# A change to a kernel

A Trainium2 kernel in raw Bass. Each change is traced through the code before it is run; then its result is given, and at the end why.

## The inputs

From the reference program:

~~~python
D_MODEL = 1024
BATCH = 1
SEQ = 512
DEPTH = 2
GRID_W = 64
CTX_LEN = 256
N_MOD = 9
D_FF = 2816
MACARON = 0.5
A_HEADS = 8
QK_NOPE = 64
QK_ROPE = 32
V_DIM = 64
Q_RANK = 384
KV_RANK = 256
A_WIDTH = A_HEADS * V_DIM
ATTN_SCALE = 1.0 / math.sqrt(QK_NOPE + QK_ROPE)
ROPE_BASE = 10000.0
Q_BLOCK = 128
CHUNK = 128
B_GROUPS = 4
B_GROUP_CH = 128
B_WIDTH = B_GROUPS * B_GROUP_CH
OFF_KV = Q_RANK
OFF_KR = Q_RANK + KV_RANK
OFF_B = OFF_KR + QK_ROPE
IN_E = OFF_B + 2 * B_WIDTH
CONV_W = 31
LN_EPS = 1e-5
RMS_EPS = 1e-6
ALPHA = (2 * DEPTH) ** 0.25
BETA = (8 * DEPTH) ** -0.25
N_EVEN = (DEPTH + 1) // 2
N_ODD = DEPTH // 2
_first_inputs = first_inputs
_narrow_inputs = first_inputs
DEPTH_2 = 1
GLA_HEADS = 4
GLA_DK = 128
GLA_DV = 128
GLA_RANK = 16
GLA_TAU = 16.0
GLA_CHUNK = 16
DIL_PATTERNS = ((128, 1), (512, 4), (2048, 16))
DIL_GROUPS = 3
DIL_HEADS = 4
DIL_DH = 128
DIL_BLOCK = 128
N_GROUPS = 4
EXPERTS_PER_GROUP = 8
N_EXPERTS = N_GROUPS * EXPERTS_PER_GROUP
TOP_K = 2
def setup_inputs(seed=0):
    out = dict(first_inputs(seed))
    for name, value in second_inputs(seed + 1).items():
        if name != "x":
            out[name + "_2"] = value
    return out
def setup_inputs(seed=0):
    import zlib
    import numpy as np
    out = dict(_drawn_inputs(seed))
    spreads = {}
    factors = {'gla_out_norm_g_2': 3.579,
     'dil_q_norm_g_2': 8.0,
     'dil_k_norm_g_2': 8.0,
     'b_branch_gate_2': 8.0,
     'b_router_group_2': 6.793,
     'b_router_expert_2': 6.36,
     'norm2_g_2': 2.827}
    for name, (base, spread) in spreads.items():
        noise = np.random.default_rng([zlib.crc32(name.encode()), seed]).standard_normal(out[name].shape)
        drawn = base * np.exp(spread * noise) if base else spread * noise
        out[name] = jnp.asarray(drawn.astype(out[name].dtype))
    for name, factor in factors.items():
        out[name] = (out[name] * factor).astype(out[name].dtype)
    return out
~~~

## The kernel

This version passes the check below. Parts that the changes do not touch are left out, as marked.

~~~python
import math
from contextlib import ExitStack
import concourse.bass as bass
from concourse import mybir
P = 128
ACT = mybir.ActivationFunctionType
ALU = mybir.AluOpType
AXX = mybir.AxisListType.X
F32 = mybir.dt.float32
F32R = mybir.dt.float32r
U32 = mybir.dt.uint32
I32 = mybir.dt.int32
D = 1024
KD = D // P
S = 512
C = 256
# ... lines 17 to 25 left out
HEADS = 8
# ... lines 27 to 34 left out
GC = 16
# ... lines 36 to 38 left out
EXPERTS = 32
# ... lines 40 to 44 left out
BLOCK = 32
# ... lines 46 to 58 left out
    def sem(self, name):
        s = self.nc.alloc_semaphore(name)
        self.stage_sems.append(s)
        return s
# ... lines 63 to 159 left out
def span(at, n):
    return slice(at, at + n) if isinstance(at, int) else bass.ds(at, n)
# ... lines 162 to 180 left out
        kk = 2 * (r - KD)
# ... lines 182 to 218 left out
        at = (1 - r % 2) * D + (r // 2) * 256 + i * 512
# ... lines 220 to 251 left out
def load_and_modulate(k, chosen, gate_rows):
    nc, a, W = k.nc, k.a, k.weights
    NT = T0 // P
    with ExitStack() as st:
        sb = lambda n, shape, dt=F32: st.enter_context(nc.sbuf_tensor(n, shape, dt))
# ... lines 257 to 260 left out
        sem = lambda n: k.sem(f"ld_{n}")
        s_x = [sem(f"tokens{i}") for i in range(NT // 2)]
# ... lines 263 to 265 left out
        s_hi, s_lo, s_done, s_xt, s_xa, s_xd, s_row, s_gate, s_cols, s_ch, s_pad, s_fold = (
# ... lines 267 to 270 left out
        half = lambda r: k.PS[r // 2][:, 512 * (r % 2):512 * (r % 2) + 512]
# ... lines 272 to 279 left out
        def _(sp):
            for name in FIRST:
                sp.dma_start(vec[COLUMN[name]:COLUMN[name] + KD, 0, :], k.flat[name]).then_inc(s_first, 16)
            sp.dma_start(k.ident[:], a["k_ident"]).then_inc(s_con, 16)
# ... lines 284 to 287 left out
        def _(pool):
# ... lines 289 to 305 left out
            for i in range(0, P, BLOCK):
                pool.tensor_copy(k.fold[i:i + BLOCK, :], k.ident[i:i + BLOCK, i:i + BLOCK]).then_inc(s_fold, 1)
        @block.tensor
        def _(pe):
            def turn_vectors(c, at):
                return pe.transpose(half(6)[:, at:at + P], vec[:, c, :], k.ident[:])
            def turn_tokens(j):
# ... lines 313 to 319 left out
                ins.then_inc(s_xt, 1)
# ... lines 321 to 331 left out
            pe.transpose(half(6)[:, 512 - 2 * KD:512], vec[0:2 * KD, 0, :], k.ident[0:2 * KD, 0:2 * KD]).then_inc(s_vt, 1)
# ... lines 333 to 359 left out
            pe.wait_ge(s_fold, P // BLOCK)
        @block.scalar
        def _(act):
# ... lines 363 to 373 left out
            for j in range(0, 2 * NT, 2):
                act.wait_ge(s_xt, j + 1)
# ... lines 376 to 386 left out
        def _(dve):
# ... lines 388 to 403 left out
            for j in range(1, 2 * NT, 2):
                dve.wait_ge(s_xt, j + 1)
# ... lines 406 to 430 left out
        for at, width in halves:
# ... lines 432 to 452 left out
def ffn_stage(k, name, l, s, idx, segments, extra=None, norm=None, gate=None):
# ... lines 454 to 459 left out
    with ExitStack() as st:
        sb = lambda n, shape, dt: st.enter_context(nc.sbuf_tensor(f"{name}_{n}", shape, dt))
# ... lines 462 to 465 left out
        sem = lambda n: k.sem(f"{name}_{n}")
# ... lines 467 to 473 left out
        if extra:
            acc, turned = sb("modulation_acc", [P, conds, 256], F32), sb("modulation_turned", [P, conds, 256], F32)
            sums = ColumnSums(k, sem, sb("partial_sums", [P, conds, 2 * (FGS + 1) * A, P // BLOCK], F32), conds, turned)
# ... lines 477 to 552 left out
        def _(act):
# ... lines 554 to 574 left out
            def normed(kk):
                if norm:
                    act.wait_ge(s_nrm, kk + 1)
                    act.activation(k.X[:, kk, 0:T], k.X[:, kk, 0:T], ACT.Identity, scale=norm[0](kk), bias=norm[1](kk)).then_inc(s_xn, 1)
# ... lines 579 to 589 left out
        def _(dve):
# ... lines 591 to 634 left out
            dve.sem_inc(s_add, CREDIT)
            def scaled(kk):
                if norm:
                    dve.tensor_tensor(k.X[:, kk, 0:T], k.X[:, kk, 0:T], k.rstd[:, 0:T], ALU.mult).then_inc(s_nrm, 1)
# ... lines 639 to 660 left out
            if gate:
                dve.wait_ge(s_gcol, 1)
                finish_modulation(dve, lambda ins: chained(dve, s_ch, n, ins), mod, cols, k.b_mod(l), idx + 2, idx + 3, conds)
                dve.sem_inc(s_gate, 1)
# ... lines 665 to 677 left out
        self.sem = {n: [k.sem(f"norm_{n}{u}") for u in range(2)] for n in STEPS}
# ... lines 679 to 683 left out
        sb = lambda n: st.enter_context(k.nc.sbuf_tensor(f"{name}_{n}", [P, KD], F32))
        self.k, self.ledger, self.gain, self.shift, self.source = k, ledger, *columns, k.X
        self.h_hi, self.h_lo = operand
        self.R, self.ssq, self.sq, self.z = bufs
        self.A, self.B, self.AG, self.AB = (sb(n) for n in ("scale", "shift", "alpha_gain", "alpha_shift"))
# ... lines 689 to 731 left out
        R = self.R[:, self.half(u)]
# ... lines 733 to 735 left out
        self.inc(act.activation(R, R, ACT.Exp, scale=-0.5), "root", u)
# ... lines 737 to 773 left out
        at = self.half(u)
# ... lines 775 to 800 left out
class Modulated(Boundary):
# ... lines 802 to 804 left out
    def columns(self, dve):
        link = lambda ins: chained(dve, self.ledger.chain, self.ledger.n, ins)
        j = 24 * self.idx
        shift, scale = self.mod[:, 0, j:j + 8], self.mod[:, 0, j + 8:j + 16]
# ... lines 809 to 816 left out
        dve.sem_inc(self.ledger.cols, 1)
class Activated(Boundary):
# ... lines 819 to 828 left out
        for kk in range(KD):
# ... lines 830 to 840 left out
    def columns(self, dve):
        dve.sem_inc(self.ledger.cols, 1)
# ... lines 843 to 849 left out
        z, of = self.z[:, kk % 4, :], dict(scale=self.gain[:, kk:kk + 1], bias=self.shift[:, kk:kk + 1])
# ... lines 851 to 854 left out
        at = self.half(u)
        self.inc(dve.tensor_tensor(self.h_lo[:, kk, at], self.z[:, kk % 4, :], self.h_hi[:, kk, at].bitcast(F32), ALU.subtract), "lo", u)
class Twice(Boundary):
# ... lines 858 to 860 left out
    def columns(self, dve):
        dve.sem_inc(self.ledger.cols, 1)
# ... lines 863 to 878 left out
        for kk in range(KD):
# ... lines 880 to 896 left out
        at = self.half(u)
# ... lines 898 to 901 left out
        for kk in range(KD):
# ... lines 903 to 936 left out
        sem = lambda n: k.sem(f"{name}_{n}")
# ... lines 938 to 1104 left out
        before = sum(extras_of(n, self.extra)[:c])
# ... lines 1106 to 1152 left out
        sem = lambda n: k.sem(f"{name}_{n}")
# ... lines 1154 to 1188 left out
        for kk in range(KD):
# ... lines 1190 to 1217 left out
class Convolution(Opening):
# ... lines 1219 to 1222 left out
        sem = lambda n: k.sem(f"{name}_{n}")
        self.s_hi, self.s_lo, self.s_tile, self.s_gate, self.s_value, self.s_edges = (
            sem("weights_hi"), sem("weights_lo"), sem("tiles"), sem("gates"), sem("values"), sem("edges"))
        self.s_spread, self.s_diag, self.s_tap, self.s_acc, self.s_out = (
            sem("tap_columns"), sem("diagonals"), sem("taps"), sem("sums"), sem("convolved"))
# ... lines 1228 to 1279 left out
    def shifts(self, eng, m, which):
# ... lines 1281 to 1284 left out
        for b, j in which:
            eng.dma_start(self.shifted[m % 3][b][j * BLOCK:(j + 1) * BLOCK, 0:width],
                          self.Y[b * BLOCK:(b + 1) * BLOCK, m, j:j + width]).then_inc(self.s_shift[m % 3], 16)
    def dve_columns(self, dve):
        first = COLUMN["o_w_dw"]
        of_taps = self.k.col[:, first:first + STACK * MAX_GROUPS * KD].rearrange("p (g j m) -> p j m g", j=STACK, m=KD)
        for b in range(STACK):
            for j in range(STACK):
                dve.tensor_copy(self.columns[j * BLOCK:(j + 1) * BLOCK, :, b, :], of_taps[b * BLOCK:(b + 1) * BLOCK, j, :, :]).then_inc(self.s_spread, 1)
    def pool_taps(self, pool, m):
        if m == 0:
            pool.wait_ge(self.s_spread, STACK * STACK)
# ... lines 1297 to 1345 left out
        for kk in range(0, 4):
# ... lines 1347 to 1350 left out
        for kk in range(4, 8):
# ... lines 1352 to 1405 left out
        sem = lambda n: k.sem(f"{name}_{n}")
# ... lines 1407 to 1414 left out
        at = SLOT * (2, 0, 1)[c]
# ... lines 1416 to 1453 left out
        sem = lambda n: k.sem(f"{name}_{n}")
# ... lines 1455 to 1471 left out
    for kk in range(KD):
# ... lines 1473 to 1479 left out
    for kk in range(KD):
# ... lines 1481 to 1507 left out
        for kk in range(KD):
# ... lines 1509 to 1515 left out
        for kk in range(KD):
# ... lines 1517 to 1520 left out
        for kk in range(KD):
# ... lines 1522 to 1525 left out
        for kk in range(KD):
            nb.act_square(act, 1, kk)
        nb.act_root(act, 1)
        for kk in range(KD):
# ... lines 1530 to 1580 left out
        for kk in range(KD):
# ... lines 1582 to 1585 left out
        for kk in range(KD):
# ... lines 1587 to 1590 left out
        for kk in range(KD):
# ... lines 1592 to 1594 left out
        for kk in range(KD):
            nb.act_square_again(act, 1, kk)
        nb.act_root(act, 1, 1)
        for kk in range(KD):
# ... lines 1599 to 1602 left out
        for kk in range(KD):
# ... lines 1604 to 1607 left out
        for kk in range(4):
# ... lines 1609 to 1617 left out
        for kk in range(KD):
# ... lines 1619 to 1623 left out
        self.nb, self.following, self.after, self.order = nb, following, after, [list(range(KD))] * 2
# ... lines 1625 to 1642 left out
        for kk in range(KD):
# ... lines 1644 to 1646 left out
        for kk in range(KD):
# ... lines 1648 to 1650 left out
        for kk in range(KD):
# ... lines 1652 to 1655 left out
        for kk in range(KD):
            nb.act_hi(act, 1, kk)
    def dve(self, dve):
        nb, after = self.nb, self.after
        nb.dve_last_sum(dve, 0, self.order[0])
        nb.dve_last_sum(dve, 1, self.order[1])
        for kk in range(KD):
# ... lines 1663 to 1679 left out
def trunk(k, room, operand, gates):
    nc, W = k.nc, k.weights
    with ExitStack() as st:
        sb = lambda n, shape, dt=F32: st.enter_context(nc.sbuf_tensor(f"trunk_{n}", shape, dt))
# ... lines 1684 to 1689 left out
        norm_bufs = sb("rstd", [P, S]), k.x_sum[:, S:S + HALF], k.X[:, :, S:S + HALF], sb("scaled", [P, 4, HALF])
        ledger = Ledger(k)
        at = [W.taken]
# ... lines 1693 to 1705 left out
        n11.idle.update(mean=5, lo=(4, 0))
# ... lines 1707 to 1723 left out
        one = base(Ffn(k, st, "f01", 0, 1, 2, MOD_IN_F01, bufs, at[-1], partials[0]))
        two = base(Ffn(k, st, "f10", 1, 0, 0, MOD_IN_F10, bufs, at[-1], partials[1]))
# ... lines 1726 to 1825 left out
        def _(dve):
            for stage in (one, two, three):
                dve.sem_inc(stage.s_add, stage.CREDIT)
# ... lines 1829 to 1866 left out
    before = k.X[:, 0, 0:T] if m == 1 else k.x_sum[:, 0:T]
# ... lines 1868 to 1871 left out
class InputNorm:
    def __init__(self, k, st, segments, z, squares, idx):
        sb = lambda n, shape: st.enter_context(k.nc.sbuf_tensor(f"n00_{n}", shape, F32))
        self.k, self.segments, self.z, self.idx = k, segments, z, idx
        self.sq, self.ssq, self.R = *squares, sb("rstd", [P, T0])
        self.A, self.B = sb("scale", [P, 2, KD]), sb("shift", [P, 2, KD])
        self.AG, self.AB = sb("alpha_gain", [P, KD]), sb("alpha_shift", [P, KD])
        sem = lambda n: k.sem(f"n00_{n}")
# ... lines 1880 to 1890 left out
        for at, n in halves:
# ... lines 1892 to 1894 left out
        for kk in range(KD):
# ... lines 1896 to 1903 left out
    def act(self, act):
        act.preload_act_table_set(LOG_EXP)
        for kk in range(KD):
# ... lines 1907 to 1914 left out
        act.activation(self.R[:], self.R[:], ACT.Exp, scale=-0.5).then_inc(self.s_root, 1)
    def act_hi(self, act, x_hi, done):
        act.wait_ge(self.s_cols, 1)
        for i, (which, at, n, kk) in enumerate(self.steps()):
            act.wait_ge(self.s_z, i + 1)
            act.activation(x_hi[:, kk, at:at + n], self.z[:, kk % 2, at:at + n], ACT.Identity, bias=self.B[:, which, kk:kk + 1]).then_inc(done, 1)
    def dve_columns(self, dve):
# ... lines 1922 to 1932 left out
        dve.sem_inc(self.s_cols, 1)
    def dve_centre(self, dve):
        dve.wait_ge(self.s_mean, 1)
        for kk in range(KD):
            dve.scalar_tensor_tensor(self.k.X[:, kk, :], self.mu, -1.0 / D, self.k.X[:, kk, :], ALU.mult, ALU.add).then_inc(self.s_cen, 1)
# ... lines 1938 to 1940 left out
        dve.tensor_scalar(self.R[:], self.var, 1.0 / D, LN_EPS, ALU.mult, ALU.add).then_inc(self.s_rs, 1)
# ... lines 1942 to 1945 left out
        of = lambda m: self.sq[:, m % 2, S:T0]
        dve.tensor_tensor(self.ssq, of(0) if kk == 1 else self.ssq, of(kk), ALU.add).then_inc(self.s_acc, 1)
    def dve_scale(self, dve, i):
        which, at, n, kk = self.steps()[i]
# ... lines 1950 to 1954 left out
        for i, (which, at, n, kk) in enumerate(self.steps()):
# ... lines 1956 to 1965 left out
        for kk in range(KD):
# ... lines 1967 to 1972 left out
        sb = lambda n, shape: st.enter_context(k.nc.sbuf_tensor(f"{name}_{n}", shape, F32R))
# ... lines 1974 to 2065 left out
        x_hi, x_lo, at = self.rhs[source]
# ... lines 2067 to 2090 left out
        sem = lambda n: k.sem(f"{name}_{n}")
# ... lines 2092 to 2236 left out
        for kk in range(kt):
# ... lines 2238 to 2252 left out
        for kk in range(KD):
# ... lines 2254 to 2257 left out
def even_mixer(k, room):
    nc, a = k.nc, k.a
    BOTH = [(0, 0, S), (1, S, C)]
    with ExitStack() as st:
        sb = lambda n, shape: st.enter_context(nc.sbuf_tensor(n, shape, F32))
# ... lines 2263 to 2276 left out
        with ExitStack() as inner:
# ... lines 2278 to 2289 left out
            def norm_job(x, squares, rstd, kt, n, width, gain, after):
# ... lines 2291 to 2299 left out
                def scale(dve, bank, s):
# ... lines 2301 to 2355 left out
        sb = lambda n, shape: outer.enter_context(nc.sbuf_tensor(n, shape, F32))
# ... lines 2357 to 2363 left out
def even_heads(k, QT, KT, V, AB, CQ, CKV, KR, UT, VT, WS, BS, rope, swap, loaded):
    nc, a = k.nc, k.a
    QUAD = HEADS // 2
    with ExitStack() as st:
        sb = lambda n, shape: st.enter_context(nc.sbuf_tensor(n, shape, F32))
# ... lines 2369 to 2458 left out
def latent_attention(k, QT, KT, V, AB, P_hi, P_lo):
# ... lines 2460 to 2462 left out
    with ExitStack() as st:
        sb = lambda n, shape: st.enter_context(nc.sbuf_tensor(n, shape, F32))
        probs, low_buf = sb("att_probs", [P, 8, T0]), sb("att_low_part", [P, 2, S])
        mx, neg, rs, ri = sb("mx", [P, 8]), sb("neg", [P, 8]), sb("rs", [P, 8]), sb("ri", [P, 8])
        sem = lambda n: k.sem(f"att_{n}")
# ... lines 2468 to 2565 left out
        def _(act):
# ... lines 2567 to 2573 left out
            def norm(n):
                act.wait_ge(s_ri, n + 1)
                act.activation(Pr(n), Pr(n), ACT.Copy, scale=ri[:, n % 8:n % 8 + 1]).then_inc(s_pa, 1)
# ... lines 2577 to 2605 left out
        R, OG = (room[:, at:at + GH * S].rearrange("p (h t) -> p h t", h=GH) for at in (0, GH * S))
# ... lines 2607 to 2631 left out
def to_rows(x):
    return x[:].rearrange("p h t -> p (h t)")
# ... lines 2634 to 2639 left out
        self.one = sb("decay_of_chunk", [P, N])
        self.before = {g: sb(f"decay_before_in_{g}", [P, N]) for g in self.LEVELS}
# ... lines 2642 to 2650 left out
        one = cut(self.one, 2)
# ... lines 2652 to 2663 left out
    def of(self, x, h, g, u):
        part = x[:, h * NCH:(h + 1) * NCH].rearrange("p (n u c) -> p n u c", u=2, c=g)[:, :, u, :]
        return part.unsqueeze(3).broadcast_to([P, NCH // (2 * g), g, GC])
    def every(self, x, h):
        return x[:, h * NCH:(h + 1) * NCH].unsqueeze(2).broadcast_to([P, NCH, GC])
def linear_attention(k, operand, R, OG, tail):
    nc, a = k.nc, k.a
    with ExitStack() as st:
        sb = lambda n, shape: st.enter_context(nc.sbuf_tensor(n, shape, F32))
# ... lines 2673 to 2681 left out
        with ExitStack() as inner:
# ... lines 2683 to 2730 left out
            def levels(h):
                def dve_part(dve, bank, s):
# ... lines 2733 to 2740 left out
                    for g, q, kk in ((2, q_pair, k_pair), (4, q_quad, k_quad)):
                        tokens = lambda x: x.rearrange("p (n c i) -> p n c i", c=g, i=GC)
# ... lines 2743 to 2760 left out
class ScanTail:
# ... lines 2762 to 2768 left out
    def act_log(self, act, t):
        act.wait_ge(self.s_sum, ST if t >= 2 else t + 1)
        act.activation(self.rs(t), self.sums(t).rearrange("p (h t) -> p h t", t=P), ACT.Ln, scale=1.0 / P, bias=self.k.rms_eps[:]).then_inc(self.s_ln, 1)
    def act_root(self, act, t):
        act.wait_ge(self.s_ln, t + 1)
        act.activation(self.rs(t), self.rs(t), ACT.Exp, scale=-0.5).then_inc(self.s_exp, 1)
# ... lines 2775 to 2791 left out
def gla_scan(k, parts, V, of_tile, masks, R, OG, tail):
# ... lines 2793 to 2795 left out
    with ExitStack() as st:
        sb = lambda n, shape: st.enter_context(nc.sbuf_tensor(f"gs_{n}", shape, F32))
# ... lines 2798 to 2800 left out
        sem = lambda n: k.sem(f"gs_{n}")
# ... lines 2802 to 2807 left out
        TURN = k.PS[3][:, 512:1024]
# ... lines 2809 to 2869 left out
        def _(act):
            def turned(t):
                act.wait_ge(s_turn, t + 1)
                act.activation(KET[:, t, :], TURN, ACT.Copy).then_inc(s_ket, 1)
# ... lines 2874 to 2919 left out
def dilated_projection(k, operand, dil, tail):
    nc, a = k.nc, k.a
    w = a["w_in_2"][0]
    with ExitStack() as st:
        sb = lambda n, shape: st.enter_context(nc.sbuf_tensor(n, shape, F32))
# ... lines 2925 to 2967 left out
        def norm(i, g, m, dst, gain, projected):
# ... lines 2969 to 2979 left out
            def scale(dve, bank, s):
# ... lines 2981 to 3000 left out
def dilated_scores(k, dil, shared, OA):
# ... lines 3002 to 3007 left out
    with ExitStack() as st:
        sb = lambda n, shape: st.enter_context(nc.sbuf_tensor(n, shape, F32))
# ... lines 3010 to 3012 left out
        sem = lambda n: k.sem(f"ds_{n}")
# ... lines 3014 to 3112 left out
        def _(act):
# ... lines 3114 to 3132 left out
            act.activation(rqs[:], k.PS[3][:, 512:512 + GROUPS * GH * ST], ACT.Ln, scale=1.0 / P, bias=k.rms_eps[:]).then_inc(s_root, 1)
            act.wait_ge(s_root, 1)
            act.activation(rqs[:], rqs[:], ACT.Exp, scale=-0.5).then_inc(s_root, 1)
# ... lines 3136 to 3148 left out
        sb = lambda n, shape: st.enter_context(nc.sbuf_tensor(n, shape, F32))
# ... lines 3150 to 3173 left out
        product_stage(k, "merge", jobs, used=[0], parts=parts, ahead=26, behind=5)
EMPTY = 1 << 15
# ... lines 3176 to 3181 stand in the diff
        sb = lambda n, shape, dt=F32: st.enter_context(nc.sbuf_tensor(n, shape, dt))
        XR = sb("x_rows", [P, ST, D])
        gates = sb("gates", [P, 2, ST])
        pairs = sb("pairs", [P, 1], I32)
        HR = sb("rt_h_rows", [P, ST, D])
        ids, tokens = sb("slot_ids", [P, ROUNDS * QUADS * SETS], U32), sb("slot_tokens", [P, ROUNDS * QUADS * SETS], U32)
# ... lines 3188 to 3193 left out
        k.raw = [room[:, c, :] for c in (8, 9)] + [k.weights.ring[:, (base + c) % SLOTS, :] for c in range(SLOTS)] + \
            [room[:, c, :] for c in range(8)] + [to_rows(MX)[:, SLOT * c:SLOT * c + SLOT] for c in (0, 1)]
        k.raw_landed = [k.sem(f"ex_raw_landed{c}") for c in range(ROOM)]
        k.gathered = [k.sem(f"ex_gathered{i}") for i in range(SETS)]
        project_and_route(k, MX, XR, HR, operands, gates, pairs, ids, tokens)
        experts(k, XR, HR, last_rows, pairs, ids, tokens, gates, out)
QUADS, QUAD, SETS, ROUNDS = EXPERTS // 4, 4, 3, 6
PHASES, ROOM = 6, 16
CHUNKS = PHASES * QUAD
def load_expert_chunk(k, sp, u, c, first):
    f, j = divmod(c, QUAD)
    if f >= 4:
        src = k.a["w_down_2"][0].rearrange("e (p k) n -> p e k n", p=P)[:, span(first + j, 1), 2 * (f % 2):2 * (f % 2) + 2, :]
    else:
        w = k.a["w_gate_2" if f < 2 else "w_up_2"][0]
        src = w.rearrange("e (p k) n -> p e k n", p=P)[:, span(first + j, 1), 4 * (f % 2):4 * (f % 2) + 4, :]
    slot = (CHUNKS * u + c) % ROOM
    sp.dma_start(k.raw[slot], src.rearrange("p e k n -> p (e k n)")).then_inc(k.raw_landed[slot], 16)
def project_and_route(k, MX, XR, HR, operands, gates, pairs, ids, tokens):
# ... lines 3213 to 3215 left out
    with ExitStack() as st:
        sb = lambda n, shape, dt=F32: st.enter_context(nc.sbuf_tensor(n, shape, dt))
# ... lines 3218 to 3220 left out
        before, eid, gid = sb("rt_before", [P, P]), sb("rt_expert_ids", [P, EXPERTS]), sb("rt_gid", [P, EXPERTS])
        LT, lg = sb("rt_logits_t", [P, S]), sb("rt_logits", [P, ST, LG])
        rstd = sb("rt_rstd", [P, ST])
        GL, EL = sb("rt_group_logits", [P, ST, EG]), sb("rt_expert_logits", [P, ST, EXPERTS])
        top, topi, gi = sb("rt_top", [P, ST, 8]), sb("rt_topi", [P, ST, 8], U32), sb("rt_group", [P, ST, 8], U32)
# ... lines 3226 to 3230 left out
        NB = ROUNDS * SETS
# ... lines 3232 to 3234 left out
        first_lane, lanes, quad = sb("rt_first_lane", [P, EXPERTS]), sb("rt_lanes", [P, 2 * ST]), sb("rt_quad", [P, 2 * ST, QUADS])
        lane, idv = sb("rt_lane", [P, P]), sb("rt_id_values", [P, 2 * ST])
        at_slot = k.X[:, :, S:S + P]
        id_row = to_rows(XR)[:, 0:2 * ST * QUADS * NB].rearrange("p (j c) -> p j c", j=2 * ST)
# ... lines 3239 to 3241 left out
        s_whi, s_wlo, s_xhi, s_xlo, s_out, s_add, s_xg, s_sq, s_sum, s_ss, s_var, s_root, s_rt = (
            sem("w_hi"), sem("w_lo"), sem("x_hi"), sem("x_lo"), sem("projected"), sem("added"), sem("gained"), sem("squared"),
            sem("square_sum"), sem("sums"), sem("variance"), sem("log"), sem("root"))
        s_ld, s_lt, s_t, s_ca, s_lg, s_ch, s_act, s_rk, s_rows, s_iota, s_gn, s_slot, s_ids = (
            sem("load"), sem("logits_t"), sem("turned"), sem("rows_copied"), sem("logits"), sem("chain"), sem("act"), sem("ranks"),
            sem("rows"), sem("iota"), sem("gates"), sem("at_slot"), sem("slot_ids"))
        s_earlier, s_tokens, s_go = sem("earlier"), sem("tokens"), sem("go")
# ... lines 3249 to 3252 left out
        TURN = lambda j: k.PS[2][:, 512 * (j % 2):512 * (j % 2) + 512]
# ... lines 3254 to 3258 left out
        def _(sp):
# ... lines 3260 to 3275 left out
            for t in range(ST):
                sp.wait_ge(s_ca, 2 * t + 2)
                sp.dma_start(k.rows_dram[t * P:(t + 1) * P, :], HR[:, t, :]).then_inc(s_rows, 16)
            sp.wait_ge(s_rows, 16 * ST)
        @block.tensor
        def _(pe):
            def logits(m):
                if m == 0:
                    pe.wait_ge(s_ld, 16 * 7)
                pe.wait_ge(s_xg, m + 1)
# ... lines 3286 to 3313 left out
            for t in range(ST):
                ins = pe.transpose(LGT[:, 64 * t:64 * t + LG], LT[0:LG, t * P:(t + 1) * P], k.ident[0:LG, 0:LG])
            ins.then_inc(s_lg, 1)
            for j in range(2 * ST):
                t, half = divmod(j, 2)
                if j >= 2:
                    pe.wait_ge(s_ca, j - 1)
                for c in range(4):
                    ins = pe.transpose(TURN(j)[:, c * P:(c + 1) * P], MX[:, 4 * half + c, t * P:(t + 1) * P], k.ident[:])
# ... lines 3323 to 3336 left out
        def _(act):
# ... lines 3338 to 3352 left out
            for m in range(KD):
                act.wait_ge(s_add, m + 1)
                act.activation(MX[:, m, :], k.X[:, m, 0:S], ACT.Copy, scale=gain(m)).then_inc(s_xg, 1)
# ... lines 3356 to 3359 left out
            act.activation(rstd[:], rstd[:], ACT.Ln).then_inc(s_root, 1)
            act.wait_ge(s_root, 1)
            act.activation(rstd[:], rstd[:], ACT.Exp, scale=-0.5).then_inc(s_rt, 1)
            act.wait_ge(s_rt, 1)
# ... lines 3364 to 3371 stand in the diff
            ins.then_inc(s_act, 1)
            act.wait_ge(s_gn, 2)
            act.activation(ex[:], ex[:], ACT.Exp).then_inc(s_act, 1)
        @block.vector
        def _(dve):
# ... lines 3377 to 3402 left out
            dve.tensor_scalar(rstd[:], SUMS, 1.0 / D, RMS_EPS, ALU.mult, ALU.add).then_inc(s_var, 1)
# ... lines 3404 to 3407 left out
            link(dve.tensor_tensor(lg[:], logits[:, :, 0:LG], rstd[:].unsqueeze(2).broadcast_to([P, ST, LG]), ALU.mult))
# ... lines 3409 to 3458 left out
            link(dve.scalar_tensor_tensor(locs[:], blk[:], -float(BLOCK), locs[:], ALU.mult, ALU.add))
            link(dve.tensor_tensor(ge[:], ge[:], by_block(idv[:]), ALU.mult))
            for half in range(2):
# ... lines 3462 to 3464 left out
                for j in range(half * ST, half * ST + ST):
                    ins = dve.tensor_tensor(id_row[:, j, :].rearrange("p (r q s) -> p r q s", r=ROUNDS, q=QUADS),
                                            quad[:, j, :].unsqueeze(1).unsqueeze(3).broadcast_to([P, ROUNDS, QUADS, SETS]),
                                            ge[:, j, :].rearrange("p (r s) -> p r s", r=ROUNDS).unsqueeze(2).broadcast_to([P, ROUNDS, QUADS, SETS]),
# ... lines 3469 to 3478 left out
            for i in range(1, ROUNDS):
                ins = dve.tensor_scalar(pf[:, i:i + 1], cmax[:], float(BLOCK * SETS * i), None, ALU.is_gt)
# ... lines 3481 to 3483 left out
            link(dve.tensor_scalar(cmax[:], cmax[:], float(QUADS // 2), -float(QUADS // 2), ALU.mult, ALU.add))
            link(dve.tensor_copy(pairs[:], cmax[:]))
            dve.wait_ge(s_ids, 1)
            link(dve.tensor_scalar(idsf[:], IDS, float(EMPTY), None, ALU.add))
            link(dve.tensor_copy(ids[:], idsf[:]))
            dve.tensor_scalar(tokens[:], ids[:], EMPTY + S - 1, None, ALU.bitwise_and).then_inc(s_tokens, 1)
        @block.gpsimd
        def _(pool):
            pool.iota(lane[:], pattern=[[1, P]], base=0, channel_multiplier=0, allow_small_or_imprecise_dtypes=True).then_inc(s_iota, 1)
            pool.iota(idv[:], pattern=[[S, 2], [P, ST]], base=-EMPTY, channel_multiplier=1, allow_small_or_imprecise_dtypes=True).then_inc(s_iota, 1)
            pool.iota(starts[:], pattern=[[BLOCK, NB]], base=0, channel_multiplier=0, allow_small_or_imprecise_dtypes=True).then_inc(s_iota, 1)
            pool.iota(ends[:], pattern=[[BLOCK, NB]], base=BLOCK, channel_multiplier=0, allow_small_or_imprecise_dtypes=True).then_inc(s_iota, 1)
            pool.iota(first_lane[:], pattern=[[0, QUADS], [BLOCK, QUAD]], base=0, channel_multiplier=0,
# ... lines 3497 to 3504 left out
            for s in range(SETS):
                pool.sem_inc(s_go, 1)
                pool.indirect_dma_start(out=HR[:, s, :], out_offset=None, in_=k.rows_dram,
                                        in_offset=bass.IndirectOffsetOnAxis(ap=tokens[:, s:s + 1], axis=0),
                                        bounds_check=S - 1, oob_is_err=False).then_inc(k.gathered[s], 16)
def experts(k, XR, HR, last_rows, pairs, ids, tokens, gates, out):
    nc = k.nc
    raw, landed = k.raw, k.raw_landed
# ... lines 3513 to 3521 stand in the diff
        block_of = lambda x, f: x[:, f // 2, P * (f % 2):P * (f % 2) + P]
        by_row = lambda x: x.rearrange("p (q a b) -> p a b q", a=2, b=2)
        by_block = lambda x: x.rearrange("p a (b q) -> p a b q", b=2)
        YS = sb("y_slots", [P, SETS, D])
        sem = lambda n: k.sem(f"ex_{n}")
        s_first, s_set, s_xt, s_xc, s_silu, s_he, s_ht, s_hc, s_ya, s_yb = (
# ... lines 3528 to 3534 stand in the diff
        s_yhi, s_ylo, s_1, s_2, s_own, s_sum, s_store = (
            sem("y_hi"), sem("y_lo"), sem("first_choice"), sem("second_choice"), sem("last_rows"), sem("sums"), sem("stored"))
# ... lines 3537 to 3539 left out
        y_hi = lambda s: last_rows[:, (8, 9, 0)[s], 0:D]
        y_lo = lambda s: last_rows[:, (8, 9, 0)[s], D:2 * D]
# ... lines 3542 to 3546 left out
        C = [k.PS[3][:, 0:512], k.PS[3][:, 512:]]
        last_round = lambda eng: eng.value_load(pairs[0:1, 0:1], min_val=0, max_val=(ROUNDS - 1) * QUADS // 2)
        LAST = QUADS // 2 - 1
        of = lambda p, u, per, n: 2 * per * p + per * u + n
        @block.sync
        def _(sp):
            def phase_done(p, u, f):
                if f % 2:
                    sp.wait_ge(s_set, of(p, u, 9, 3 * (f // 2) + 3))
                else:
                    sp.wait_ge(s_first, of(p, u, 3, f // 2 + 1))
            def loads(p, u, phases=PHASES):
                for f in range(phases):
                    phase_done(p, u, f)
                    for j in range(QUAD):
                        if f < 2:
                            load_expert_chunk(k, sp, u, QUAD * (f + 4) + j, 8 * (p % 4) + 4 * u)
                        elif u == 0:
                            load_expert_chunk(k, sp, 1, QUAD * (f - 2) + j, 8 * (p % 4) + 4)
                        else:
                            load_expert_chunk(k, sp, 0, QUAD * (f - 2) + j, 8 * ((p + 1) % 4))
# ... lines 3568 to 3570 left out
            for s in range(SETS):
                sp.wait_ge(s_xg[s], 16)
# ... lines 3573 to 3586 left out
            for t in range(ST):
                sp.wait_ge(s_sum, 2 * t + 2)
                sp.dma_start(rows[:, t, :], XR[:, t, :]).then_inc(s_store, 16)
            sp.wait_ge(s_store, 16 * ST)
# ... lines 3591 to 3605 stand in the diff
                pool.tensor_copy(id_now[u][:], ids[:, span(of(p, u, SETS, 0), SETS)]).then_inc(s_id, 1)
                pool.wait_ge(s_id, of(p, u, 1, 1))
                for s in range(SETS):
                    pool.wait_ge(s_ya, of(p, u, SETS, SETS + s + 1))
                    pool.wait_ge(s_yb, of(p, u, SETS, SETS + s + 1))
                    pool.sem_inc(s_go, 1)
                    pool.indirect_dma_start(out=k.expert_out, out_offset=bass.IndirectOffsetOnAxis(ap=id_now[u][:, s:s + 1], axis=0),
# ... lines 3613 to 3618 stand in the diff
            pool.iota(lanes, pattern=[[1, S]], base=0, channel_multiplier=0, allow_small_or_imprecise_dtypes=True).then_inc(s_lane, 1)
            pool.wait_ge(s_clear, 3)
            for s in range(SETS):
                pool.sem_inc(s_go, 1)
                pool.indirect_dma_start(out=k.expert_out, out_offset=bass.IndirectOffsetOnAxis(ap=id_last[:, s:s + 1], axis=0),
                                        in_=YS[:, s, :], in_offset=None, bounds_check=2 * S - 1, oob_is_err=False).then_inc(s_ys[s], 16)
            pool.wait_ge(s_gd, 16)
            for s in range(SETS):
                pool.sem_inc(s_go, 1)
# ... lines 3628 to 3633 stand in the diff
                    scatter(p, u)
            for i in range(1, LAST):
                for u in range(2):
# ... lines 3637 to 3641 left out
                pool.wait_ge(s_ys[s], of(n, 0, 16, 32))
            pool.sem_inc(s_landed, 1)
# ... lines 3644 to 3649 stand in the diff
            def hidden_out(s, p, u):
                act.wait_ge(s_ht, of(p, u, SETS, s + 1))
                act.activation(HT(s), C[s % 2].rearrange("p (a c) -> p a c", a=2), ACT.Copy).then_inc(s_hc, 1)
            def rows_left(s, p, u):
                act.wait_ge(s_set, of(p, u, 9, 6 + s + 1))
                act.wait_ge(s_ys[s], of(p, u, 16, 16))
                act.activation(YS[:, s, 0:512], Y(s)[:, 0:512], ACT.Copy).then_inc(s_ya, 1)
            def rows_of_x(j):
                act.wait_ge(s_xr, j + 1)
                act.activation(XR[:, j // 2, 512 * (j % 2):512 * (j % 2) + 512], C[(j + 1) % 2], ACT.Copy).then_inc(s_xra, 1)
            def rows_hi(s, p):
                act.wait_ge(s_set, of(p, 1, 9, 6 + s + 1))
                for at in (0, 512):
                    act.activation(y_hi(s)[:, at:at + 512], Y(s)[:, at:at + 512], ACT.Copy, scale=gate_last[:, s:s + 1]).then_inc(s_yhi, 1)
# ... lines 3664 to 3689 left out
            unit(n, 0)
            unit(n, 1, last=True)
# ... lines 3692 to 3701 stand in the diff
                dve.tensor_tensor(by_block(HE(s)), by_block(HE(s)), by_row(U(s)), ALU.mult).then_inc(s_he, 1)
            def rows_right(s, p, u):
                dve.wait_ge(s_set, of(p, u, 9, 6 + s + 1))
# ... lines 3705 to 3712 left out
            def add_chosen(t):
                dve.wait_ge(s_xra, 2 * t + 2)
                dve.wait_ge(s_y[t], 16)
                for c, done in ((0, s_1), (1, s_2)):
                    if c:
                        dve.wait_ge(s_1, t + 1)
                    dve.scalar_tensor_tensor(XR[:, t, :], taken(t)[:, c, :], gates[:, c, t:t + 1], XR[:, t, :], ALU.mult, ALU.add).then_inc(done, 1)
            def unit(p, u, last=False):
# ... lines 3721 to 3732 stand in the diff
                unit(p, 0)
                unit(p, 1)
# ... lines 3735 to 3738 left out
            dve.tensor_copy(token_last[:], tokens[:, span(of(n, 1, SETS, 0), SETS)]).then_inc(s_token, 1)
# ... lines 3740 to 3751 left out
            for t in range(ST):
                dve.wait_ge(s_2, t + 1)
                for half in range(2):
                    at = slice(512 * half, 512 * half + 512)
                    dve.wait_ge(s_own, 2 * t + half + 1)
# ... lines 3757 to 3767 stand in the diff
                for c in range(4):
                    ins = pe.transpose(C[(j + 1) % 2][:, c * P:(c + 1) * P], k.X[:, 4 * half + c, t * P:(t + 1) * P], k.ident[:])
                ins.then_inc(s_xr, 1)
            def turn_h(s, p, u):
                pe.wait_ge(s_he, of(p, u, SETS, s + 1))
                for f in range(4):
                    ins = pe.transpose(C[s % 2][:, f * P:(f + 1) * P], block_of(HE(s), f), k.ident[:])
                ins.then_inc(s_ht, 1)
            def side_by_side(out, s, x, f, u, at, start, stop):
                for j in range(QUAD):
                    lanes = slice(BLOCK * j, BLOCK * (j + 1))
                    ins = pe.matmul(out[lanes], x[:, lanes], raw[(CHUNKS * u + QUAD * f + j) % ROOM][:, at:at + 512], start=start, stop=stop)
                return ins
            def phase(f, s, p, u):
                if s == 0:
                    for j in range(QUAD):
                        n = CHUNKS * u + QUAD * f + j
                        pe.wait_ge(landed[n % ROOM], 48 * p + 16 * (n // ROOM + 1))
                if f < 4:
                    for i in range(4):
                        kk = 4 * (f % 2) + i
                        ins = side_by_side(G(s) if f < 2 else U(s), s, XT[:, s, kk, :], f, u, 512 * i, kk == 0, kk == KD - 1)
# ... lines 3790 to 3794 left out
                if f % 2:
                    ins.then_inc(s_set, 1)
# ... lines 3797 to 3803 stand in the diff
                for s in range(SETS):
                    phase(1, s, p, u)
# ... lines 3806 to 3813 left out
                def between(j):
                    if last:
# ... lines 3816 to 3825 stand in the diff
                pe.wait_ge(s_hc, of(p, u, SETS, 2))
                between(0)
# ... lines 3828 to 3840 left out
            def own(t, sets):
                for half in range(2):
# ... lines 3843 to 3848 left out
                                            stop=s == SETS - 1 and part is y_lo)
                    if SETS - 1 in sets:
# ... lines 3851 to 3858 stand in the diff
                unit(p, 0)
                unit(p, 1)
            for i in range(1, LAST):
# ... lines 3862 to 3866 left out
            pe.wait_ge(s_xra, 2 * ST)
# ... lines 3868 to 3880 left out
def build(nc, a, out, stop=None):
# ... lines 3882 to 3894 left out
    with ExitStack() as st:
        sb = lambda n, shape, dt=F32: st.enter_context(nc.sbuf_tensor(n, shape, dt))
        k.ident, k.ones = sb("ident", [P, P]), sb("ones", [P, P])
        k.fold = sb("fold", [P, BLOCK])
# ... lines 3899 to 3907 left out
        k.PS = [st.enter_context(nc.psum_tensor(f"banks{i}", [P, 1024], F32)) for i in range(4)]
# ... lines 3909 to 3912 left out
        BOTH = [(0, 0, S), (1, S, C)]
# ... lines 3914 to 3976 left out
~~~

## The check

Each version is built for the chip and then run in the instruction-level simulator with its race detector on. The run must end, and the outputs must be finite and agree with the reference within bounds. A version can fail by a data race, a semaphore race, a deadlock, NaN or inf, wrong values, a read of memory that it has not written, or a refusal by the build. The simulator fills memory that was never written with NaN and refuses most reads of bytes that still belong to an earlier tile. The race detector takes semaphore waits and drains, with what follows from them, as order. Queue order serves between TensorE's matmuls and transposes, except in the row-tile case below; on another engine it does not order a compute instruction's write after an earlier compute instruction's read, whatever the distance. It also counts as data races, when nothing orders them, two engines on one PSUM bank and 32-partition quadrant, reads included; two matmuls from different row tiles of one tiling mode into one bank and quadrant; and two Pool instructions in which different Q7 cores both read or both write the same 16 partitions, the cores being counted from each operand's start partition. A wait on an engine's compute instruction covers its earlier compute instructions. Most reads of SBUF or PSUM bytes last written under another tensor's name are refused, padding included.

## Change 1, to the kernel above

~~~diff
--- before.py
+++ after.py
@@ -3176,6 +3176,7 @@
 def mixture(k, MX, out):
     nc, a = k.nc, k.a
     k.rows_dram = nc.dram_tensor("normed_rows", (S, D), F32).ap()
+    k.slots_dram = nc.dram_tensor("slots_tokens", (P, ROUNDS * QUADS * SETS), U32).ap()
     k.expert_out = nc.dram_tensor("expert_outputs", (2 * S, D), F32).ap()
     k.gates_dram = nc.dram_tensor("chosen_gates", (2 * S, 1), F32).ap()
     with ExitStack() as st:
@@ -3364,8 +3365,7 @@
             for j in range(2 * ST):
                 t, half = divmod(j, 2)
                 act.wait_ge(s_t, j + 1)
-                act.activation(HR[:, t, :].rearrange("p (b k a) -> p b k a", b=KD, k=KD)[:, :, 4 * half:4 * half + 4, :],
-                               TURN(j).rearrange("p (k a b) -> p b k a", k=4, b=KD), ACT.Copy, scale=rstd[:, t:t + 1]).then_inc(s_ca, 1)
+                act.activation(HR[:, t, 512 * half:512 * half + 512], TURN(j), ACT.Copy, scale=rstd[:, t:t + 1]).then_inc(s_ca, 1)
             act.wait_ge(s_gn, 1)
             for t in range(ST):
                 ins = act.activation(eg[:, t, :], GL[:, t, 0:NG], ACT.Exp, bias=neg[:, t:t + 1], accum_out=gs[:, t:t + 1])
@@ -3513,9 +3513,14 @@
     with ExitStack() as st:
         sb = lambda n, shape, dt=F32: st.enter_context(nc.sbuf_tensor(n, shape, dt))
         id_now = [sb(f"ids_now{i}", [P, SETS], U32) for i in range(2)]
-        token_now = [sb(f"tokens_now{i}", [P, SETS], U32) for i in range(2)]
+        quarter_now = [sb(f"quarters_now{i}", [P, QUAD, SETS], U32) for i in range(2)]
+        quarters = to_rows(XR)[:, SETS * KD * P:SETS * KD * P + QUAD * ROUNDS * QUADS * SETS].bitcast(U32).rearrange("p (j c) -> p j c", j=QUAD)
+        quarter_of = sb("quarter_of", [P, 1])
+        quarter_rows = k.rows_dram.rearrange("s (q w) -> (s q) w", q=4)
         id_last, token_last, gate_last = sb("ids_last", [P, SETS], U32), sb("tokens_last", [P, SETS]), sb("gates_last", [P, SETS])
         XG = HR[:, 0:SETS, :]
+        XQ = lambda s, j: XG[:, s, D // 4 * j:D // 4 * j + D // 4]
+        EVERY_EIGHTH = lambda s, kk: XG[:, s, :].rearrange("p (c b) -> p b c", b=KD)[:, kk, :]
         XT = to_rows(XR)[:, 0:SETS * KD * P].rearrange("p (s k c) -> p s k c", s=SETS, k=KD)
         HE = lambda s: k.X[:, 2 * s:2 * s + 2, S:]
         HT = lambda s: HR[:, SETS, DE * s:DE * s + DE].rearrange("p (a c) -> p a c", a=2) if s < 2 else k.X[:, 6:8, S:]
@@ -3528,7 +3533,8 @@
             sem("first_half"), sem("set_done"), sem("x_turned"), sem("x_copied"), sem("silu"), sem("hidden"),
             sem("h_turned"), sem("h_copied"), sem("y_left"), sem("y_right"))
         s_xg, s_ys = k.gathered, [sem(f"scattered{i}") for i in range(SETS)]
-        s_tok, s_id, s_go, s_xr, s_xra = sem("tokens_now"), sem("ids_now"), sem("go"), sem("x_rows"), sem("x_rows_act")
+        s_tok, s_id, s_go, s_xr, s_xra = sem("quarters_now"), sem("ids_now"), sem("go"), sem("x_rows"), sem("x_rows_act")
+        s_put, s_spread, s_lane_of, s_quarters = sem("tokens_put_away"), sem("tokens_spread"), sem("quarter_of"), sem("quarters")
         s_y = [sem(f"chosen{t}") for t in range(ST)]
         s_landed, s_gd, s_gate, s_clear, s_lane, s_token, s_hot = (
             sem("rows_landed"), sem("gates_stored"), sem("gates_last"), sem("last_ids"), sem("lanes"), sem("last_token"), sem("last_hot"))
@@ -3591,15 +3597,16 @@
         @block.gpsimd
         def _(pool):
             def gather(p, u):
-                pool.wait_ge(s_xt, of(p, u, 6, 6))
+                pool.wait_ge(s_xc, of(p, u, 12, 12))
                 b = (u + 1) % 2
-                pool.tensor_copy(token_now[b][:], tokens[:, span(of(p, u, SETS, SETS), SETS)]).then_inc(s_tok, 1)
+                pool.tensor_copy(quarter_now[b][:], quarters[:, :, span(of(p, u, SETS, SETS), SETS)]).then_inc(s_tok, 1)
                 pool.wait_ge(s_tok, of(p, u, 1, 1))
                 for s in range(SETS):
-                    pool.sem_inc(s_go, 1)
-                    pool.indirect_dma_start(out=XG[:, s, :], out_offset=None, in_=k.rows_dram,
-                                            in_offset=bass.IndirectOffsetOnAxis(ap=token_now[b][:, s:s + 1], axis=0),
-                                            bounds_check=S - 1, oob_is_err=False).then_inc(s_xg[s], 16)
+                    for j in range(QUAD):
+                        pool.sem_inc(s_go, 1)
+                        pool.indirect_dma_start(out=XQ(s, j), out_offset=None, in_=quarter_rows,
+                                                in_offset=bass.IndirectOffsetOnAxis(ap=quarter_now[b][:, j, s:s + 1], axis=0),
+                                                bounds_check=4 * S - 1, oob_is_err=False).then_inc(s_xg[s], 16)
             def scatter(p, u):
                 for s in range(SETS):
                     pool.wait_ge(s_ys[s], of(p, u, 16, 16))
@@ -3613,6 +3620,9 @@
                                             in_=YS[:, s, :], in_offset=None, bounds_check=2 * S - 1, oob_is_err=False).then_inc(s_ys[s], 16)
             first = last_round(pool)
             n = first + LAST
+            for q in range(4):
+                pool.memset(quarter_of[32 * q:32 * q + 32, :], float(q)).then_inc(s_lane_of, 1)
+            pool.wait_ge(s_lane_of, 4)
             pool.tensor_copy(id_last[:], ids[:, span(of(n, 1, SETS, 0), SETS)]).then_inc(s_clear, 1)
             pool.memset(gate_last[:], 0.0).then_inc(s_clear, 1)
             pool.memset(YS[:], 0.0).then_inc(s_clear, 1)
@@ -3628,6 +3638,7 @@
                 pool.indirect_dma_start(out=gate_last[:, s:s + 1], out_offset=None, in_=k.gates_dram,
                                         in_offset=bass.IndirectOffsetOnAxis(ap=id_last[:, s:s + 1], axis=0),
                                         bounds_check=2 * S - 1, oob_is_err=False).then_inc(s_gate, 16)
+            pool.wait_ge(s_quarters, 1)
             with pool.Fori(0, first + 1) as p:
                 for u in range(2):
                     gather(p, u)
@@ -3644,6 +3655,11 @@
         @block.scalar
         def _(act):
             act.sem_inc(s_ya, SETS)
+            act.dma_start(k.slots_dram, tokens[:]).then_inc(s_put, 16)
+            act.wait_ge(s_put, 16)
+            for j in range(QUAD):
+                for q in range(4):
+                    act.dma_start(quarters[32 * q:32 * q + 32, j, :], k.slots_dram[BLOCK * j:BLOCK * (j + 1), :]).then_inc(s_spread, 16)
             def silu(s, p, u):
                 act.wait_ge(s_set, of(p, u, 9, s + 1))
                 act.activation(by_block(HE(s)), by_row(G(s)), ACT.Silu).then_inc(s_silu, 1)
@@ -3692,10 +3708,15 @@
         @block.vector
         def _(dve):
             dve.sem_inc(s_yb, SETS)
-            def x_out(i, p, u):
-                dve.wait_ge(s_xt, of(p, u, 6, i + 1))
+            def x_out(i):
+                dve.wait_ge(s_xt, i + 1)
                 s, half = i % SETS, i // SETS
-                dve.tensor_copy(XT[:, s, 4 * half:4 * half + 4, :].rearrange("p k c -> p (k c)"), C[(i + 1) % 2]).then_inc(s_xc, 1)
+                dve.tensor_copy(XT[:, s, 4 * half:4 * half + 4, :].rearrange("p k c -> p (k c)"), C[(i + 1) % 2]).then_inc(s_xc, 2)
+            def turn_quarters(s, p, u):
+                dve.wait_ge(s_set, of(p, u, 9, 3 + s + 1))
+                dve.wait_ge(s_xg[s], of(p, u, 64, 64 + 16))
+                for j in range(QUAD):
+                    dve.transpose(XT[:, s, :, BLOCK * j:BLOCK * (j + 1)], XQ(s, j).rearrange("p (c k) -> p k c", k=KD)).then_inc(s_xc, 1)
             def hidden(s, p, u):
                 dve.wait_ge(s_silu, of(p, u, SETS, s + 1))
                 dve.wait_ge(s_set, of(p, u, 9, 3 + s + 1))
@@ -3721,12 +3742,15 @@
                 for s in range(SETS):
                     hidden(s, p, u)
                 if not last:
-                    for i in range(6):
-                        x_out(i, p, u + 1)
+                    for s in range(SETS):
+                        turn_quarters(s, p, u)
                     for s in range(SETS):
                         rows_right(s, p, u)
             for i in range(6):
-                x_out(i, 0, 0)
+                x_out(i)
+            dve.wait_ge(s_lane_of, 4)
+            dve.wait_ge(s_spread, 256)
+            dve.tensor_scalar(quarters, quarters, 4.0, quarter_of[:], ALU.mult, ALU.add).then_inc(s_quarters, 1)
             first = last_round(dve)
             n = first + LAST
             with dve.Fori(0, first + 1) as p:
@@ -3757,11 +3781,11 @@
                     dve.tensor_tensor(XR[:, t, at], OWN(t)[:, at], XR[:, t, at], ALU.add).then_inc(s_sum, 1)
         @block.tensor
         def _(pe):
-            def turn_x(i, p, u):
+            def turn_x(i):
                 s, half = i % SETS, i // SETS
-                pe.wait_ge(s_xg[s], of(p, u, 16, 16))
+                pe.wait_ge(s_xg[s], 16)
                 for c in range(4):
-                    ins = pe.transpose(C[(i + 1) % 2][:, c * P:(c + 1) * P], XG[:, s, (4 * half + c) * P:(4 * half + c + 1) * P], k.ident[:])
+                    ins = pe.transpose(C[(i + 1) % 2][:, c * P:(c + 1) * P], EVERY_EIGHTH(s, 4 * half + c), k.ident[:])
                 ins.then_inc(s_xt, 1)
             def turn_rows(j):
                 t, half = divmod(j, 2)
@@ -3797,7 +3821,7 @@
                 elif s == SETS - 1:
                     ins.then_inc(s_first, 1)
             def unit(p, u, last=False):
-                pe.wait_ge(s_xc, of(p, u, 6, 6))
+                pe.wait_ge(s_xc, of(p, u, 12, 12))
                 for s in range(SETS):
                     pe.wait_ge(s_ya, of(p, u, SETS, s + 1))
                     phase(0, s, p, u)
@@ -3816,10 +3840,6 @@
                         if j >= 2:
                             pe.wait_ge(s_xra, j - 1)
                         turn_rows(j)
-                    elif j < 6:
-                        if j >= 2:
-                            pe.wait_ge(s_xc, of(p, u, 6, 6 + j - 1))
-                        turn_x(j, p, u + 1)
                 pe.wait_ge(s_hc, of(p, u, SETS, 1))
                 phase(4, 0, p, u)
                 turn_h(2, p, u)
@@ -3851,8 +3871,8 @@
                         ins.then_inc(s_own, 1)
             for i in range(6):
                 if i >= 2:
-                    pe.wait_ge(s_xc, i - 1)
-                turn_x(i, 0, 0)
+                    pe.wait_ge(s_xc, 2 * i - 2)
+                turn_x(i)
             first = last_round(pe)
             n = first + LAST
             with pe.Fori(0, first + 1) as p:
~~~

### Trace

1. Hunks in order.
   - `k.slots_dram`: a new DRAM tensor [128, 144] U32.
   - The `HR` copy now keeps feature order instead of permuting.
   - `token_now` becomes `quarter_now` [P, 4, 3]. `quarters` is placed in XR, and `quarter_of`, `quarter_rows`, `XQ` and `EVERY_EIGHTH` are new.
   - Four new semaphores.
   - Pool: `gather` issues 12 quarter DMAs, `quarter_of` memsets are added, and there is a wait on `s_quarters`.
   - ACT: tokens go to DRAM and return as 16 DMAs.
   - DVE: `x_out` only at the start (+2 each), then `turn_quarters` (+1 each), plus one `tensor_scalar`.
   - PE: `turn_x` only at the start; `unit` waits on counts of 12; the in-unit turns are removed.

2. Does the feature order agree with the weights? They are loaded as `"e (p k) n -> p e k n"`, so chunk kk, partition c holds feature 8c+kk. Before, column b*128+16k+a of HR held feature 128k+8a+b = 8(16k+a)+b. Now HR is natural, and `EVERY_EIGHTH(s, kk)` picks columns 8c+kk, c = 0..127. The PE transpose gives XT[c, s, kk, slot] = h[8c+kk]. `rows_dram` is written from HR, so it is natural too. Consistent.

3. Does the quarter path give the same XT?
   - The DMA puts slots row 32j+i at `quarters[32q+i, j, :]`. `tensor_scalar` makes it 4*token+q.
   - `quarter_rows` row 4t+q is columns 256q..256q+255 of token t. So XQ(s,j)[32q+i, 8c+k] = h[slot 32j+i][256q+8c+k].
   - The view `"p (c k) -> p k c"` has eight 32-column blocks. Transposing each 32x32 block gives [32q+c, k, i], which is feature 8(32q+c)+k at slot 32j+i.
   - The destination `XT[:, s, :, 32j:32j+32]` is [P, 8, 32] with step 128. All 128 slots are covered for j = 0..3. The values match step 2.

4. Empty slots: tokens keep bit 32768, so the index is at least 131072, above `4 * S - 1` = 2047, and the row is skipped. The fp32 arithmetic is far below 2^24, hence exact. Stale bytes in the skipped rows are from HR itself, all of which ACT wrote (t = 0..3, both halves), so they are finite and carry the same name.

5. Where does `quarters` lie? XT ends at 3*8*128 = 3072, and quarters takes 4*6*8*3 = 576 more, up to 3648 of XR's 4096. `id_row` used 8*8*18 = 1152 columns in the earlier stage, below 3072. The bitcast stays inside tensor XR. ACT later writes XR row 3 in `rows_of_x(6)` and `(7)`. Could that hit a last gather's read of quarters? The Pool copy is waited through `s_tok` before its DMA; then follow s_xg, DVE, s_xc, PE `unit`, s_xr, ACT. Ordered. The definition of `lanes` is among the lines left out, so its place cannot be compared with columns 3072..3647.

6. Who writes quarters first? ACT sends tokens to DRAM, waits `s_put` 16, then issues 4*4 = 16 DMAs at 16 each: 256. DVE waits `s_spread` 256, the full total, as the Trainium skill's DMA page demands for completion. The 16 destinations are disjoint. `quarter_of` comes from four Pool memsets, 4 increments, and both Pool and DVE wait for 4. The memsets start at 0, 32, 64 and 96 and cover disjoint partitions. DVE increments `s_quarters`, and Pool waits for it before its first gather. Tokens were written in the previous block; Pool reads `ids` at the top of this one the same way, across the block end.

7. Counts for `s_xc`. Start: 6*2 = 12. PE before turn i waits 2i-2; for i = 2 that is 2, x_out(0) done, freeing C[1]; for i = 5 it is 8, x_out(3) done, freeing C[0]. Each non-last unit adds 3*4 = 12. `of(p,u,12,12)` is 24p+12u+12: 12 at (0,0), 24 at (0,1), 36 at (1,0). All increments come from DVE, in order.

8. Counts for `s_xg[s]`. The initial gather gives 16, then 4*16 = 64 per gather. `turn_quarters(s,p,u)` waits 128p+64u+80: 80 at (0,0), 144 at (0,1), 208 at (1,0). Four DMAs share a semaphore, but only their full total is waited, and the next gather is issued only after `s_xc`. The SP wait for 16 can be met only by the initial load, since no gather starts before it. Closed.

9. Overwrites. Does a gather overwrite XG still being read? It waits `s_xc` for 12 of its unit. At (0,0) that follows all PE turns through s_xt; later it follows all DVE transposes themselves. Does `turn_quarters` overwrite XT under matmuls? It waits `s_set` at 18p+9u+3+s+1, phase 3 of set s; XT is used in phases 0..3 only. `quarter_now[b]` is rewritten two gathers later, after DVE has waited for its old DMAs.

10. Does removing the in-unit PE turns remove needed order? turn_h(2) reuses C[0] and keeps its `s_hc` wait of 1; `between(0)` in the last unit, which writes C[1], stays behind `s_hc` 2. G and U for the next unit sit behind `s_xc`, which DVE raises after its three `hidden` calls. At the first unit, `s_xc` 12 covers both C banks. Remaining Y-bank waits are in unchanged or omitted lines.

11. Can it lock? Pool gather(p,u) needs s_xc for unit (p,u), already raised in the previous unit. DVE `turn_quarters` needs that gather and PE's phase 3; PE's phase 3 does not wait for `turn_quarters` of the same unit. `rows_right` follows and releases the scatter, which comes after the gather. At the start DVE's x_outs need only PE and the initial gather. No cycle in the printed lines. An omitted wait using old `s_xt` or `s_xg` counts cannot be ruled out.

12. Legality. The skill allows 32x32 VectorE transposes SBUF to SBUF; both dimensions divide by 32. It does not say whether fp32 or a 3-D view is accepted. DVE reads 1-stride-8 data at element-aligned addresses. PE reading with step 8 in SBUF is a plain free-dimension step. `tensor_scalar` takes a [P,1] fp32 pointer with U32 streams, which DVE converts. ACT DMAs do not cast. Added SBUF is 2*36+4 bytes, about 76 per partition before padding.

13. Weighing. No certain fault appears. The riskiest new access is the DVE transpose writing XT beside PE's matmuls and reading quarters of XG; `dve.wait_ge(s_set, of(p, u, 9, 3 + s + 1))` and `dve.wait_ge(s_xg[s], of(p, u, 64, 64 + 16))` close it. Residual doubt is the transpose form in the builder and the omitted placement of `lanes`. The forecast is that it passes.

Verdict before the run: it passes the check (chance of passing: 75 in 100).

### Result

The version passed the check. It also gave the right result on a Trainium2 chip.

## Why change 1 passed

A near version failed with a data race:

~~~text
RaceCondition: Serialization hazard (Pool instruction with Q7 core 0 writing SBUF partitions 32-47 then Pool instruction with Q7 core 2 writing SBUF partitions 32-47): the earlier instruction is Pool instruction #203 and engine Pool is only synchronized with Pool instructions through #201 when the current instruction issues; two Q7 cores both reading, or both writing, the same 16 SBUF partitions at the same time can corrupt data and hang the Pool engine (seen on trn2 hardware). Make the Pool engine wait for the earlier instruction's completion before it issues the current one.
Earlier instruction:
[cut]
~~~

From that version to this one:

~~~diff
--- before.py
+++ after.py
@@ -3623,4 +3623,5 @@
             for q in range(4):
                 pool.memset(quarter_of[32 * q:32 * q + 32, :], float(q)).then_inc(s_lane_of, 1)
+            pool.wait_ge(s_lane_of, 4)
             pool.tensor_copy(id_last[:], ids[:, span(of(n, 1, SETS, 0), SETS)]).then_inc(s_clear, 1)
             pool.memset(gate_last[:], 0.0).then_inc(s_clear, 1)
~~~

The easiest place to break is the Pool queue around the four added memsets `pool.memset(quarter_of[32 * q:32 * q + 32, :], float(q))`. By the check's rule, Q7 cores are counted from each operand's start partition, so the memset that starts at partition 32 has its core 0 writing partitions 32 onward. The next Pool instruction, `pool.tensor_copy(id_last[:], ...)`, starts at partition 0 and has core 2 on partitions 32-47. Two cores would then write the same 16 partitions, and nothing on the Pool queue holds back the later instruction.

`pool.wait_ge(s_lane_of, 4)` closes this: all four memsets have completed before the copy issues. The near version differs only by lacking that line. Its message names core 0 writing partitions 32-47, then core 2 writing partitions 32-47, with Pool synchronized only through #201 while #203 is the earlier instruction. That likely is the memset for q = 1 followed by the copy into `id_last`; the message as printed does not name the operands.

The four memsets need no wait among themselves, since they write disjoint partitions. The rule comes from the message and the check's text; the GPSIMD page supports its base, that consecutive Pool instructions are no barrier between cores.

The quarter gathers and DVE transposes are ordered by the `s_xg`, `s_set` and `s_xc` waits.

The trace in hindsight. The forecast was right, but the trace missed the riskiest place. Step 6 mentions the wait on `s_lane_of` and the disjoint partitions, yet treats the wait as cover for the readers of `quarter_of`; it never compares the memsets with the following `id_last` copy, where cores 0 and 2 would meet on partitions 32-47. Step 13 is false in "The riskiest new access is the DVE transpose": the near version fails at the Pool memsets, closed by `pool.wait_ge(s_lane_of, 4)`. The recounted semaphore totals (12 and 12 per unit, 16 then 64 per gather, 256) hold. The pass settles the doubts of step 12 on the fp32 3-D transpose form and of steps 5 and 11 on left-out lines, for the build and simulator; the chip result was right as well.

To carry over. When a change adds Pool instructions on operands that start at partition 32, 64 or 96, count the Q7 cores from each start partition and, where different cores would both read or both write the same 16 partitions, check that a completion wait or a drain on Pool separates them from any later such Pool instruction, even if the tensors differ.
